# A change to a kernel

A Trainium2 kernel in raw Bass. Each change is traced through the code before it is run; then its result is given, and at the end why.

## The inputs

From the reference program:

~~~python
D_MODEL = 1024
BATCH = 1
SEQ = 1024
DEPTH = 2
N_EVEN = (DEPTH + 1) // 2
N_ODD = DEPTH // 2
NORM_EPS = 1e-5
GLA_HEADS = 4
GLA_DK = 64
GLA_DV = 128
GLA_KEY = GLA_HEADS * GLA_DK
GLA_VAL = GLA_HEADS * GLA_DV
GLA_GATE_RANK = 16
GLA_GATE_NORMALIZER = 16.0
GLA_CHUNK = 64
RWKV_HEADS = 8
RWKV_HEAD = 64
RWKV_W = RWKV_HEADS * RWKV_HEAD
RWKV_DECAY_RANK = 64
RWKV_A_RANK = 64
RWKV_LN_EPS = 64e-5
RWKV_SHIFT = 3 * RWKV_W + RWKV_DECAY_RANK + RWKV_A_RANK
MIX0 = GLA_VAL + RWKV_W
SPLIT0 = [GLA_KEY, 2 * GLA_KEY, 2 * GLA_KEY + GLA_VAL,
          2 * GLA_KEY + GLA_VAL + GLA_GATE_RANK,
          2 * GLA_KEY + GLA_VAL + GLA_GATE_RANK + RWKV_SHIFT]
IN0 = 2 * GLA_KEY + GLA_VAL + GLA_GATE_RANK + RWKV_SHIFT + MIX0
SPLIT_RWKV = [RWKV_W, 2 * RWKV_W, 3 * RWKV_W, 3 * RWKV_W + RWKV_DECAY_RANK]
SWA_Q_HEADS = 16
SWA_KV_HEADS = 4
SWA_GROUP = SWA_Q_HEADS // SWA_KV_HEADS
SWA_HEAD = 64
WINDOW = 128
ROPE_DIMS = SWA_HEAD // 4
ROPE_THETA = 500000.0
def setup_inputs(seed: int = 0) -> dict:
    key = jax.random.key(seed)
    ks = jax.random.split(key, 24)
    f32 = jnp.float32
    nrm = lambda k, s: jax.random.normal(k, s, f32)
    return {
        "x": nrm(ks[0], (BATCH, SEQ, D_MODEL)),
        "norm_w": 1.0 + 0.02 * nrm(ks[1], (DEPTH, D_MODEL)),
        "w_in0": nrm(ks[2], (N_EVEN, D_MODEL, IN0)) * D_MODEL ** -0.5,
        "gla_gk_up": nrm(ks[3], (N_EVEN, GLA_GATE_RANK, GLA_KEY)) * GLA_GATE_RANK ** -0.5,
        "gla_gk_bias": 0.1 * nrm(ks[4], (N_EVEN, GLA_KEY)),
        "gla_norm_w": 1.0 + 0.02 * nrm(ks[5], (N_EVEN, GLA_DV)),
        "rwkv_mu": jax.random.uniform(ks[6], (N_EVEN, RWKV_SHIFT), f32),
        "rwkv_w0": jax.random.uniform(ks[7], (N_EVEN, RWKV_W), f32, -4.0, 1.0),
        "rwkv_w_up": nrm(ks[8], (N_EVEN, RWKV_DECAY_RANK, RWKV_W)) * 0.5 * RWKV_DECAY_RANK ** -0.5,
        "rwkv_a0": 0.2 * nrm(ks[9], (N_EVEN, RWKV_W)),
        "rwkv_a_up": nrm(ks[10], (N_EVEN, RWKV_A_RANK, RWKV_W)) * 0.5 * RWKV_A_RANK ** -0.5,
        "rwkv_k_k": 0.85 + 0.05 * nrm(ks[11], (N_EVEN, RWKV_W)),
        "rwkv_k_a": 1.0 + 0.05 * nrm(ks[12], (N_EVEN, RWKV_W)),
        "rwkv_r_k": 0.1 * nrm(ks[13], (N_EVEN, RWKV_HEADS, RWKV_HEAD)),
        "rwkv_ln_w": 1.0 + 0.02 * nrm(ks[14], (N_EVEN, RWKV_W)),
        "rwkv_ln_b": 0.02 * nrm(ks[15], (N_EVEN, RWKV_W)),
        "w_out0": nrm(ks[16], (N_EVEN, MIX0, D_MODEL)) * MIX0 ** -0.5,
        "w_in1": nrm(ks[17], (N_ODD, D_MODEL, IN1)) * D_MODEL ** -0.5,
        "b_in1": 0.02 * nrm(ks[18], (N_ODD, SWA_QKV)),
        "attn_sinks": 0.5 * nrm(ks[19], (N_ODD, SWA_Q_HEADS)),
        "w_out1": nrm(ks[20], (N_ODD, MIX1, D_MODEL)) * MIX1 ** -0.5,
        "b_out1": 0.02 * nrm(ks[21], (N_ODD, D_MODEL)),
        "final_norm_w": 1.0 + 0.02 * nrm(ks[22], (D_MODEL,)),
    }
def setup_inputs(seed=0):
    import zlib
    import numpy as np
    out = dict(_drawn_inputs(seed))
    spreads = {}
    factors = {'gla_gk_bias': 3.512,
     'gla_norm_w': 101.02,
     'rwkv_w_up': 3.812,
     'rwkv_k_k': 71.96,
     'rwkv_k_a': 2.891,
     'rwkv_ln_w': 128.466,
     'rwkv_ln_b': 118.995,
     'b_in1': 106.64,
     'attn_sinks': 200.0,
     'b_out1': 47.891,
     'final_norm_w': 22.606,
     'rwkv_r_k': 8.0,
     'w_in1': 4.582,
     'w_out1': 4.341}
    for name, (base, spread) in spreads.items():
        noise = np.random.default_rng([zlib.crc32(name.encode()), seed]).standard_normal(out[name].shape)
        drawn = base * np.exp(spread * noise) if base else spread * noise
        out[name] = __import__('jax').numpy.asarray(drawn.astype(out[name].dtype))
    for name, factor in factors.items():
        out[name] = (out[name] * factor).astype(out[name].dtype)
    return out
~~~

## The kernel

This version passes the check below. Parts that the changes do not touch are left out, as marked.

~~~python
import math
from contextlib import ExitStack
import concourse.bass as bass
from concourse import mybir
F = mybir.dt.float32
FR = mybir.dt.float32r
I32 = mybir.dt.int32
ALU = mybir.AluOpType
ACT = mybir.ActivationFunctionType
AX = mybir.AxisListType
ds = bass.ds
P = 128
# ... lines 13 to 18 left out
HB = 512
PAIRS = 4
# ... lines 21 to 44 left out
def trunk(nc, x, w0t, wup, gkup, wout0, w1t, wv1, bv1, wout1, par, bout1, fnorm, ident_d, istack_d, bdones_d,
          maska_d, scan_d, maskd_d, maskb_d, cos_d, sin_d, band_d, out):
    root = ExitStack()
    with root:
# ... lines 49 to 53 left out
        banks = root.enter_context(nc.psum_tensor("ps", [P, 8, HB], F))
        PS = [banks[:, i, :] for i in range(8)]
        par_sb = sb("par", [P, NPAR])
        ident = sb("ident", [P, P])
# ... lines 58 to 67 left out
        rows = {n: sem("rows_" + n) for n in ("done", "added", "normed")}
# ... lines 69 to 71 left out
        def norm_transpose(rows, normed, scratch, high, low, norm_name, load=None, extra_load=None,
# ... lines 73 to 83 left out
            with nc.Block() as block:
                @block.sync
                def _(sp):
                    if rows is not None:
                        for t in range(TT):
                            sp.dma_start(rows[:, t, :], load[:, t, :]).then_inc(row_in[t], 16)
# ... lines 90 to 92 left out
                def _(pool):
# ... lines 94 to 96 left out
                def _(act):
                    act.wait_ge(eps_set, again + 1)
                    for t in range(TT if rows is not None else 0):
# ... lines 100 to 102 left out
                        act.activation(scratch, rows[:, t, :], ACT.Square, accum_out=ms[:, t:t + 1]).then_inc(squared, 1)
# ... lines 104 to 106 left out
                    for g in range(2 * TT):
                        half, k = divmod(g, KT)
                        act.wait_ge(turned, g0 + g + 1)
                        act.activation(high[:, k, half * HB:(half + 1) * HB], PS[g % 4][:], ACT.Copy,
                                       scale=col(norm_name, k)).then_inc(kept_act, 1)
                @block.vector
                def _(dve):
                    dve.memset(eps, EPS).then_inc(eps_set, 1)
                    for t in range(TT if rows is not None else 0):
# ... lines 116 to 118 left out
                        dve.tensor_scalar(normed[:, t, :], rows[:, t, :], rs[:, t:t + 1], None, ALU.mult).then_inc(scaled, 1)
                        if t == 3:
                            dve.wait_ge(const_in, 16 * 3)
                    for g in range(2 * TT):
                        half, k = divmod(g, KT)
                        cols = slice(half * HB, (half + 1) * HB)
# ... lines 125 to 129 left out
                def _(pe):
                    pe.wait_ge(const_in, 16 * 3)
                    for g in range(16):
                        half, k = divmod(g, KT)
                        if g % KT == 0 and rows is not None:
# ... lines 135 to 137 left out
                        for j in range(4):
                            last = pe.transpose(PS[g % 4][:, j * P:(j + 1) * P],
                                                normed[:, 4 * half + j, k * P:(k + 1) * P], ident[:])
# ... lines 141 to 150 left out
        with layer0:
# ... lines 152 to 162 left out
            with half1:
# ... lines 164 to 180 left out
                with nc.Block() as block:
                    @block.sync
                    def _(sp):
                        sp.dma_start(par_sb[:], par).then_inc(const_in, 16)
                        sp.dma_start(ident[:], ident_d).then_inc(const_in, 16)
# ... lines 186 to 195 left out
            with loop:
                chunks0(nc, sb, sem, loop, banks, AR, BK, VT, QK, GV, G, GG, small, ident, istack, maska_d, maskd_d,
# ... lines 198 to 204 left out
            mix_and_out_project(nc, sem, PS, AR, VT, SG, bdones, col, small,
                                x.rearrange("(t p) d -> p t d", p=P), ar_tiles, bk_tiles, H1, VQ, SQ, wo_in, row_in,
                                row_turn(), next_loads, rms, TT, rows, h1_dram, h1_out)
        layer1 = ExitStack()
        with layer1:
# ... lines 210 to 245 left out
            attend(nc, sb, sem, layer1, staged, WH, WL, KH, KL, PS, QT, KTT, V1, SG1, band, band_in, small, col, ident,
# ... lines 247 to 249 left out
            out_project(nc, sem, PS, SG1, WH, WL, WOH, WOL, QT, (BO, FN), (bout1, fnorm), small, SIN[:],
                        out.rearrange("(t p) d -> p t d", p=P), split, rms, 2 * TT, rows, row_in, turn)
def project0(nc, sem, PS, HNH, HNL, WA, WBK, WRAW, WH, WL, parts, wup_sb, xw, gk_sb, gkup, gate_row, gate_dram,
# ... lines 253 to 287 left out
    with nc.Block() as block:
        @block.sync
        def _(sp):
# ... lines 291 to 306 left out
        def _(pool):
# ... lines 308 to 319 left out
        def _(pe):
            def tile(n, par):
# ... lines 322 to 324 left out
                for h in range(2):
                    cols = slice(h * HB, (h + 1) * HB)
# ... lines 327 to 329 left out
            def low_rank(p):
# ... lines 331 to 333 left out
                for j in range(2):
                    for h in range(2):
                        last = pe.matmul(PS[4 + 2 * j + h][:], wup_sb[:, (PAIRS * j + p) * P:(PAIRS * j + p + 1) * P],
                                         xw[:, h * HB:(h + 1) * HB], start=True, stop=True)
# ... lines 338 to 343 left out
            for p in range(PAIRS):
                for j in range(3):
                    if p or j:
                        tile(3 * p + j + 1, (3 * p + j + 1) % 2)
                    if j == 1:
                        pe.wait_ge(kk_sq, p + 1)
                        pe.wait_ge(low_kept, 2 * p + 1)
                        for h in range(2):
                            last = pe.matmul(PS[4 + h][:], bdones[:], sq[:, h * HB:(h + 1) * HB], start=True, stop=True)
# ... lines 353 to 359 left out
            for j in range(GP):
                for h in range(2):
                    last = pe.matmul(PS[4 + 2 * j + h][:], gk_sb[:, j * P:(j + 1) * P], mixd[0:16, h * HB:(h + 1) * HB],
# ... lines 363 to 369 left out
        def _(act):
            def keep(n, dst, func, **kw):
                act.wait_ge(tile_done, n + 1)
                for h in range(2):
                    ins = act.activation(dst[:, h * HB:(h + 1) * HB], tile_bank[n % 2][h][:], func, **kw)
                ins.then_inc(tile_kept, 1)
            def keep_raw(n):
                if n >= 2:
                    act.wait_ge(mixed, n - 1)
                keep(n, RAW[:, n % 2, 1:T + 1], ACT.Copy)
# ... lines 380 to 383 left out
            for p in range(PAIRS):
# ... lines 385 to 388 left out
                for j, bias in enumerate(("w0", "a0")):
                    act.wait_ge(low_done, 2 * p + j + 1)
                    for h in range(2):
                        ins = act.activation((sw, sa)[j][:, h * HB:(h + 1) * HB], PS[4 + 2 * j + h][:], ACT.Sigmoid,
# ... lines 393 to 405 left out
                for h in range(2):
                    ins = act.activation(nrm[:, h * HB:(h + 1) * HB], PS[4 + h][:], ACT.Sqrt)
# ... lines 408 to 412 left out
            for h in range(2):
                ins = act.activation(mixd[0:16, h * HB:(h + 1) * HB], tile_bank[W0_GLOW % 2][h][0:16, :], ACT.Copy)
# ... lines 415 to 417 left out
            for j in range(GP):
                z = (nrm, cum)[j]
                act.wait_ge(gz_done, j + 1)
                for h in range(2):
                    ins = act.activation(z[:, h * HB:(h + 1) * HB], PS[4 + 2 * j + h][:], ACT.Identity, bias=col("gk_bias", j))
                ins.then_inc(gz_kept, 1)
            for j in range(GP):
                l = (e2, sw)[j]
                keep(W0_GLA + j, QK[:, 0, j, :], ACT.Copy, scale=GLA_SCALE)
# ... lines 427 to 436 left out
            for j in range(2, 4):
                keep(W0_GLA + j, QK[:, 1, j % 2, :], ACT.Copy)
            act.wait_ge(g_scaled, 4)
            for j in range(4):
                keep(W0_GLA + 4 + j, GV[:, j, :], ACT.Copy)
            for j in range(KT):
                if j:
                    act.wait_ge(gate_out, 16 * j)
                keep(W0_GATE + j, gate_row, ACT.Silu)
# ... lines 446 to 448 left out
        def _(dve):
# ... lines 450 to 518 left out
def chunks0(nc, sb, sem, ctx, banks, AR, BK, VT, QK, GV, G, GG, small, ident, istack, maska_d, maskd_d, maskb_d,
# ... lines 520 to 523 left out
    HEADS = 2 * PAIRS
    JOIN = LEVELS - 2
    B = C // 2
    QTR = [(e, b, slice(e * C + b * B, e * C + (b + 1) * B)) for e in range(2) for b in range(2)]
    def half(i):
        return slice(i * C, (i + 1) * C)
    def flat(b):
        return b[:].rearrange("p h t -> p (h t)")
# ... lines 532 to 541 left out
    near = buf("near", [P, LEVELS, B], I32)
    first = buf("first", [P, C], I32)
    eye = buf("eye", [P, B])
    BA = [buf(f"BA{i}", [P, 2, PAIRS, 2, C]) for i in range(2)]
    AK = [buf(f"AK{i}", [P, 2, PAIRS, 2, C]) for i in range(2)]
    TM = [shared(HEADS, B) for _ in range(JOIN + 1)]
    X, T21 = shared(HEADS, B), shared(HEADS, B)
    XT0 = shared(HEADS, C)
    XT = [buf(f"XTL{i}", [P, HEADS, C]) for i in range(2)]
    VS, KS, BT = ([buf(f"{n}{i}", [P, PAIRS, 2, C]) for i in range(2)] for n in ("VS", "KS", "BT"))
    AKV, RR, U = (buf(n, [P, HEADS, C]) for n in ("AKV", "RR", "U"))
    S = [buf(f"S{i}", [P, PAIRS, C]) for i in range(4)]
    SD = buf("SD", [P, PAIRS, C])
    KP, BP = shared(PAIRS, P), shared(PAIRS, P)
    OC, SQ = buf("OC", [P, HEADS, C]), buf("CSQ", [P, HEADS, C])
# ... lines 557 to 565 left out
    bank = [banks[:, i, :] for i in range(8)]
    PAIR, STATE = banks[:, 0:2, :], banks[:, 2:4, :]
    names = ("gate_in masks_in masks_set zeroed presets spare_zero "
             "b_prod a_prod k_prod t_prod x_prod xt_prod x12_prod as_prod u_prod m_prod akv_prod rs_prod o_prod "
             "gls_prod qs_prod go_prod turned "
             "ba_kept x0_kept ga_kept ak_kept tm_kept x_kept xt_kept t21_kept x12_kept rr_kept u_kept s_kept akv_kept "
# ... lines 572 to 584 left out
    def tokens(d, e=None, b=None):
        at = d * P + (0 if e is None else e * C) + (0 if b is None else b * B)
        return slice(at, at + (P if e is None else C if b is None else B))
    with nc.Block() as block:
        @block.sync
        def _(sp):
# ... lines 591 to 595 left out
            for h in range(2):
                n, cols = (h + 1) * ND // 2, slice(h * HB, (h + 1) * HB)
# ... lines 598 to 609 left out
        def _(pool):
# ... lines 611 to 637 left out
            def bonus(d):
                after(pool, "rs_prod", d + 1)
                r = AR[:, 1, :, tokens(d)]
                pool.tensor_tensor(r, r, BK[:, 1, :, tokens(d)], ALU.mult).then_inc(s["rk"], 1)
            pool.wait_ge(gate_out, 16 * KT)
            pool.memset(S[0][:], 0.0)
            pool.memset(GS[0][:], 0.0)
            for b in GA:
                ins = pool.memset(b[:], 0.0)
            ins.then_inc(s["zeroed"], 1)
            pool.wait_ge(s["zeroed"], 1)
            for p in range(ND + 2):
                n, o = p, p - 1
                if 0 <= o < ND:
                    decay_state(2 * o)
                if 0 <= o - 1:
                    square_output(o - 1)
                if n < ND:
                    scale_keys(KP, BK[:, 1], G, n, "k", "k_scaled")
                if 0 <= o - 1:
                    scale_output(o - 1)
                if n < ND:
                    scale_keys(BP, BK[:, 0], G, n, "b", "b_scaled")
                if 0 <= o < ND:
                    decay_state(2 * o + 1)
                    square_gla(o)
                if n < ND:
                    scale_keys(GKP, QK[:, 1], GG, n, "gk", "gk_scaled")
                if 0 <= o < ND:
                    bonus(o)
        @block.tensor
        def _(pe):
            turns = [0]
            def heads():
                return ((a, q, a * PAIRS + q) for q in range(PAIRS) for a in range(2))
            def turn(count, src):
                after(pe, "turn_kept", turns[0])
                turns[0] += 1
                for q in range(count):
                    last = pe.transpose(bank[7][:, q * P:(q + 1) * P], src(q), ident[:])
                last.then_inc(s["turned"], 1)
            def cross(d, left, done):
                for q in range(PAIRS):
                    for e in range(2):
                        for a in range(2):
                            last = pe.matmul(bank[a][half(e), q * P:(q + 1) * P], left[half(a), q, tokens(d, e)],
                                             AR[half(a), :, q, tokens(d, e)], start=True, stop=True)
                last.then_inc(s[done], 1)
            def near_and_gla(d):
                after(pe, "ba_kept", d + 1)
                after(pe, "x0_kept", d + 1)
                for q in range(PAIRS):
                    for e, b, rows in QTR:
                        for a in range(2):
                            pe.matmul(bank[a][rows, q * B:(q + 1) * B], AR[half(a), 0, q, tokens(d, e, b)],
                                      BK[half(a), 0, q, tokens(d, e, b)], start=True, stop=True)
                for j in range(GP):
                    for e in range(2):
                        for a in range(2):
                            last = pe.matmul(bank[a][half(e), P + j * C:P + (j + 1) * C], QK[half(a), 1, j, tokens(d, e)],
                                             QK[half(a), 0, j, tokens(d, e)], start=True, stop=True)
                last.then_inc(s["a_prod"], 1)
            def join(d, l):
                x = TM[0] if l == 1 else X
                if l == 1:
                    after(pe, "ga_kept", d + 1)
                else:
                    after(pe, "x_kept", JOIN * d + l - 1)
                for a, q, h in heads():
                    for e, b, rows in QTR:
                        last = pe.matmul(bank[4][rows, h * B:(h + 1) * B], BA[d % 2][rows, a, q, 0, b * B:(b + 1) * B],
                                         x[rows, h, :], start=True, stop=True)
                last.then_inc(s["t_prod"], 1)
            def extend(d, l):
                xt = XT0 if l == 1 else XT[d % 2]
                after(pe, "tm_kept", JOIN * d + l)
                if l == 1:
                    after(pe, "x12_kept", d)
                    after(pe, "spare_zero", 1)
                else:
# ... lines 718 to 724 stand in the diff
                    for e, b, rows in QTR:
                        last = pe.matmul(bank[6][rows, h * C + b * B:h * C + (b + 1) * B], TM[l][rows, h, :],
                                         xt[rows, h, b * B:(b + 1) * B], start=True, stop=True)
                last.then_inc(s["xt_prod"], 1)
            def join_halves(d):
                after(pe, "x_kept", JOIN * (d + 1))
                for a, q, h in heads():
                    for e in range(2):
                        upper, lower = QTR[2 * e][2], QTR[2 * e + 1][2]
                        last = pe.matmul(bank[4][lower, h * B:(h + 1) * B], BA[d % 2][upper, a, q, 0, B:C],
                                         X[upper, h, :], start=True, stop=True)
                last.then_inc(s["t_prod"], 1)
            def extend_halves(d):
                after(pe, "t21_kept", d + 1)
                after(pe, "xt_kept", JOIN * (d + 1))
                for a, q, h in heads():
                    for e in range(2):
                        upper, lower = QTR[2 * e][2], QTR[2 * e + 1][2]
                        last = pe.matmul(bank[6][upper, h * C + B:(h + 1) * C], T21[lower, h, :],
                                         XT[d % 2][lower, h, B:C], start=True, stop=True)
                last.then_inc(s["x12_prod"], 1)
            def read_state(d, e):
                c = 2 * d + e
                after(pe, "s_kept", c)
                if e == 0:
                    after(pe, "akv_kept", d + 1)
                for q in range(PAIRS):
                    for a in range(2):
                        last = pe.matmul(bank[2 + a][half(e), q * C:(q + 1) * C], AR[half(a), 0, q, tokens(d, e)],
                                         S[c % 4][half(a), q, :], start=True, stop=True)
                last.then_inc(s["as_prod"], 1)
            def solve(d, e):
                c = 2 * d + e
                after(pe, "x12_kept", d + 1)
                for a, q, h in heads():
                    last = pe.matmul(bank[2][half(e), h * C:(h + 1) * C], XT[d % 2][half(e), h, :], RR[half(e), h, :],
                                     start=True, stop=True)
                last.then_inc(s["u_prod"], 1)
            def add_keys(d, e):
                after(pe, "rr_kept", 2 * d + e + 1)
                for a, q, h in heads():
                    pe.matmul(bank[3][half(a), q * C:(q + 1) * C], KS[d % 2][half(e), q, a, :], VS[d % 2][half(e), q, a, :],
                              start=(q == 0), stop=False, skip_group_check=True)
            def add_solved(d, e):
                c = 2 * d + e
                after(pe, "u_kept", c + 1)
                for a, q, h in heads():
                    last = pe.matmul(bank[3][half(a), q * C:(q + 1) * C], BT[d % 2][half(e), q, a, :], U[half(e), h, :],
                                     start=False, stop=True, skip_group_check=True)
                last.then_inc(s["m_prod"], 1)
            def state_output(d):
                after(pe, "ak_kept", min(d + 2, ND))
                for q in range(PAIRS):
                    for e in range(2):
                        for a in range(2):
                            last = pe.matmul(bank[a][half(e), q * C:(q + 1) * C], AR[half(a), 1, q, tokens(d, e)],
                                             S[(2 * d + e) % 4][half(a), q, :], start=(q == 0), stop=False,
                                             skip_group_check=True)
                last.then_inc(s["rs_prod"], 1)
            def near_output(d):
                after(pe, "rs_prod", d + 1)
                for a, q, h in heads():
                    for left, right in ((AK[d % 2][:, a, q, 1, :], VS[d % 2][:, q, a, :]),
                                        (BA[d % 2][:, a, q, 1, :], U[:, h, :])):
                        for e in range(2):
                            last = pe.matmul(bank[a][half(e), q * C:(q + 1) * C], left[half(e)], right[half(e)],
                                             start=False, stop=True, skip_group_check=True)
                last.then_inc(s["o_prod"], 1)
            def key_values(d):
                after(pe, "ak_kept", d + 1)
                for a, q, h in heads():
                    for e in range(2):
                        last = pe.matmul(bank[2][half(e), h * C:(h + 1) * C], AK[d % 2][half(e), a, q, 0, :],
                                         VS[d % 2][half(e), q, a, :], start=True, stop=True)
                last.then_inc(s["akv_prod"], 1)
            def gla_state(d):
                after(pe, "ga_kept", min(d + 2, ND))
                after(pe, "o_centred", d)
                after(pe, "turn_kept", turn_no["gk", d])
                for j in range(GP):
                    for e in range(2):
                        for a in range(2):
                            last = pe.matmul(bank[e][half(a), j * P:(j + 1) * P], GKT[half(e), j, half(a)],
                                             GVT[half(e), 2 * j + a, :], start=True, stop=True)
                last.then_inc(s["gls_prod"], 1)
            def gla_state_output(d):
                after(pe, "gs_kept", 2 * d + 2)
                for j in range(GP):
                    for e in range(2):
                        for a in range(2):
                            last = pe.matmul(bank[a][half(e), j * P:(j + 1) * P], QK[half(a), 0, j, tokens(d, e)],
                                             GS[(2 * d + e) % 3][half(a), j, :], start=(j == 0), stop=False,
                                             skip_group_check=True)
                last.then_inc(s["qs_prod"], 1)
            def gla_near_output(d):
                after(pe, "qs_prod", d + 1)
                for j in range(GP):
                    for a in range(2):
                        for e in range(2):
# ... lines 824 to 829 stand in the diff
                n, o = p, p - 1
# ... lines 831 to 857 stand in the diff
                    read_state(o, 1)
# ... lines 859 to 869 stand in the diff
                        after(pe, "ga_kept", 1)
                    cross(n, BK[:, 1], "k_prod")
# ... lines 872 to 877 stand in the diff
                    extend(n, 4)
# ... lines 879 to 902 stand in the diff
        @block.vector
        def _(dve):
            def keep_cross(dst, d, prod, done):
                after(dve, prod, d + 1)
                dve.tensor_tensor(dst[d % 2][:].rearrange("p a q k t -> p a q (k t)"),
                                  PAIR.rearrange("p a (q k) -> p a q k", q=PAIRS),
                                  maska[:].rearrange("p k t -> p (k t)").unsqueeze(1).unsqueeze(1)
                                  .to_broadcast([P, 2, PAIRS, P]), ALU.mult).then_inc(s[done], 1)
            def keep_first_turned(d):
                dve.copy_predicated(XT0[:].rearrange("p (a q) t -> p a q t", a=2),
                                    first[:].unsqueeze(1).unsqueeze(1).to_broadcast([P, 2, PAIRS, C]),
                                    PAIR.rearrange("p a (q k t) -> p a q k t", q=PAIRS, k=2)[:, :, :, 0, :]
                                    ).then_inc(s["x0_kept"], 1)
            def keep_products(d):
                after(dve, "a_prod", d + 1)
                dve.copy_predicated(TM[0][:].rearrange("p (a q) t -> p a q t", a=2),
                                    near[:, 0].unsqueeze(1).unsqueeze(1).to_broadcast([P, 2, PAIRS, B]),
                                    PAIR[:, :, 0:P].rearrange("p a (q t) -> p a q t", q=PAIRS))
                dve.copy_predicated(GA[d % 2][:], maska[:, 1].unsqueeze(1).unsqueeze(1).to_broadcast([P, 2, GP, C]).bitcast(I32),
                                    PAIR[:, :, P:2 * P].rearrange("p a (j t) -> p a j t", j=GP)).then_inc(s["ga_kept"], 1)
            def keep_join(d, l):
                after(dve, "t_prod", (JOIN + 1) * d + l)
                dve.copy_predicated(TM[l][:], near[:, l].unsqueeze(1).to_broadcast([P, HEADS, B]),
                                    bank[4][:, 0:HEADS * B].rearrange("p (h t) -> p h t", h=HEADS)).then_inc(s["tm_kept"], 1)
            def right_side(d, e):
                c = 2 * d + e
                after(dve, "as_prod", c + 1)
                after(dve, "akv_kept", d + 1)
                dve.tensor_tensor(RR[half(e)].rearrange("p (a q) v -> p a (q v)", a=2), STATE[half(e), :, 0:PAIRS * C],
                                  AKV[half(e)].rearrange("p (a q) v -> p a (q v)", a=2), ALU.add).then_inc(s["rr_kept"], 1)
            def new_state(d, e):
                c = 2 * d + e
                after(dve, "m_prod", c + 1)
                after(dve, "s_decayed", c + 1)
                dve.tensor_tensor(S[(c + 1) % 4][:].rearrange("p q v -> p (q v)"), SD[:].rearrange("p q v -> p (q v)"),
                                  bank[3][:, 0:PAIRS * C], ALU.add).then_inc(s["s_kept"], 1)
            def new_gla_state(d):
                after(dve, "gls_prod", d + 1)
                for e in range(2):
                    c = 2 * d + e
                    if e:
                        dve.wait_ge(s["gs_kept"], 2 * d + 1)
                    for j in range(GP):
                        ins = dve.scalar_tensor_tensor(out=GS[(c + 1) % 3][:, j, :], in0=GS[c % 3][:, j, :],
                                                       scalar=GG[:, j, c:c + 1], in1=bank[e][:, j * P:(j + 1) * P],
                                                       op0=ALU.mult, op1=ALU.add)
                    ins.then_inc(s["gs_kept"], 1)
            def centre(d):
                after(dve, "o_prod", d + 1)
                after(dve, "o_scaled", d)
                o = PAIR[:, :, 0:PAIRS * C]
                dve.tensor_reduce(osum, o.rearrange("p a (q v) -> p a q v", q=PAIRS), AX.X, ALU.add
                                  ).then_inc(s["o_summed"], 1)
                dve.wait_ge(s["o_summed"], d + 1)
                dve.scalar_tensor_tensor(out=OC[:].rearrange("p (a q) v -> p a q v", a=2),
                                         in0=osum.rearrange("p (a q) -> p a q", a=2).unsqueeze(3).to_broadcast([P, 2, PAIRS, C]),
                                         scalar=-1.0 / C, in1=o.rearrange("p a (q v) -> p a q v", q=PAIRS),
                                         op0=ALU.mult, op1=ALU.add).then_inc(s["o_centred"], 1)
            def variance(d):
                after(dve, "o_squared", d + 1)
                dve.tensor_reduce(ovar, OQ[:], AX.X, ALU.add).then_inc(s["o_reduced"], 1)
            def invert_output(d):
                after(dve, "o_rooted", d + 1)
                dve.reciprocal(ovar, ovar).then_inc(s["o_inverted"], 1)
            def gla_norm_of(d):
                after(dve, "g_squared", d + 1)
                dve.tensor_reduce(gss, GQ, AX.X, ALU.add).then_inc(s["g_reduced"], 1)
            def scale_gla(d):
                after(dve, "g_rooted", d + 1)
                dve.reciprocal(gss, gss).then_inc(s["g_inverted"], 1)
                dve.wait_ge(s["g_inverted"], d + 1)
                dve.tensor_tensor(GO[:], GO[:], gss.unsqueeze(2).to_broadcast([P, 2 * GP, P]), ALU.mult
                                  ).then_inc(s["g_scaled"], 1)
            def gate_gla(d):
                dve.wait_ge(s["turned"], turn_no["go", d])
                if d == 0:
                    dve.wait_ge(s["gate_in"], 16)
                sg = SG[:, 0:4, tokens(d)]
                dve.scalar_tensor_tensor(out=sg, in0=bank[7][:].rearrange("p (h t) -> p h t", h=2 * GP), scalar=gla_norm,
                                         in1=sg, op0=ALU.mult, op1=ALU.mult).then_inc(s["turn_kept"], 1)
            dve.wait_ge(gate_out, 16 * KT)
            dve.memset(leps, LN_EPS)
            dve.memset(geps, EPS)
            dve.memset(bank[6][:], 0.0).then_inc(s["spare_zero"], 1)
            dve.wait_ge(s["masks_in"], 48)
            dve.tensor_tensor(near[:], maskd[:, :, 0:B], maskd[:, :, B:C], ALU.bitwise_or)
            dve.tensor_tensor(first[:], maskb[:, 0, 0, :], maskb[:, 0, 1, :], ALU.bitwise_or)
            dve.tensor_tensor(eye[:], istack[:, 0:B], istack[:, B:C], ALU.add).then_inc(s["masks_set"], 1)
            dve.wait_ge(s["masks_set"], 1)
            dve.wait_ge(s["presets"], 1)
            dve.wait_ge(s["zeroed"], 1)
            keep_cross(BA, 0, "b_prod", "ba_kept")
            keep_first_turned(0)
            keep_products(0)
            for p in range(ND + 2):
                n, o = p, p - 1
                ahead, back = n < ND, 0 <= o < ND
                if 0 <= o - 1:
                    variance(o - 1)
                if ahead:
                    keep_join(n, 1)
                if back:
                    right_side(o, 0)
                    new_gla_state(o)
                if 0 <= o - 1:
                    invert_output(o - 1)
                if ahead:
                    keep_join(n, 2)
                if back:
                    new_state(o, 0)
                if ahead:
                    keep_join(n, 3)
                if back:
                    right_side(o, 1)
                if ahead:
                    keep_cross(AK, n, "k_prod", "ak_kept")
                if back:
                    gla_norm_of(o)
                if ahead:
                    keep_join(n, 4)
                if back:
                    new_state(o, 1)
                    scale_gla(o)
                    centre(o)
                if n + 1 < ND:
                    keep_cross(BA, n + 1, "b_prod", "ba_kept")
                    keep_first_turned(n + 1)
                if back:
                    gate_gla(o)
                if n + 1 < ND:
                    keep_products(n + 1)
        @block.scalar
        def _(act):
            def keep(dst, src, done):
                act.activation(dst, src, ACT.Copy).then_inc(s[done], 1)
            def keep_turn(dst, name, d):
                act.wait_ge(s["turned"], turn_no[name, d])
                n = GP if name == "gk" else PAIRS
# ... lines 1041 to 1047 stand in the diff
                after(act, "t_prod", (JOIN + 1) * (d + 1))
                keep(flat(T21), bank[4][:, 0:HEADS * B], "t21_kept")
            def keep_x12(d):
                after(act, "x12_prod", d + 1)
                keep(XT[d % 2][:, :, B:C], bank[6][:].rearrange("p (h t) -> p h t", h=HEADS)[:, :, B:C], "x12_kept")
            def keep_solved(d, e):
                after(act, "u_prod", 2 * d + e + 1)
                keep(U[half(e)].rearrange("p h v -> p (h v)"), bank[2][half(e), :], "u_kept")
            def keep_key_values(d):
                after(act, "akv_prod", d + 1)
                keep(flat(AKV), bank[2][:], "akv_kept")
            def keep_gla(d):
                after(act, "go_prod", d + 1)
                keep(GO[:].rearrange("p (j a) v -> p a j v", a=2), PAIR[:, :, 0:GP * P].rearrange("p a (j v) -> p a j v", j=GP), "go_kept")
            def root_gla(d):
                after(act, "g_reduced", d + 1)
                act.activation(gss, gss, ACT.Sqrt, scale=1.0 / P, bias=geps).then_inc(s["g_rooted"], 1)
            def root_output(d):
                after(act, "o_reduced", d + 1)
                act.activation(ovar, ovar, ACT.Sqrt, scale=1.0 / C, bias=leps).then_inc(s["o_rooted"], 1)
            act.wait_ge(gate_out, 16 * KT)
            act.wait_ge(s["masks_set"], 1)
            for b in TM:
                act.activation(b[:], eye[:].unsqueeze(1).to_broadcast([P, HEADS, B]), ACT.Copy)
            act.activation(XT0[:], istack[:].unsqueeze(1).to_broadcast([P, HEADS, C]), ACT.Copy).then_inc(s["presets"], 1)
            for p in range(ND + 2):
                n, o = p, p - 1
                ahead, back = n < ND, 0 <= o < ND
                if 0 <= o - 1:
                    root_output(o - 1)
                if ahead:
                    keep_x(n, 1)
                if back:
                    keep_solved(o, 0)
                if ahead:
                    keep_turn(VS[n % 2][:].rearrange("p q a v -> p (q a v)"), "v", n)
                    keep_x(n, 2)
                    keep_turn(KS[n % 2][:].rearrange("p q a v -> p (q a v)"), "k", n)
                if back:
                    keep_gla(o)
                if 0 <= o - 1:
                    keep_turn(AR[:, 0, :, tokens(o - 1)], "o", o - 1)
                if ahead:
                    keep_x(n, 3)
                if back:
                    keep_solved(o, 1)
                if ahead:
                    keep_turn(BT[n % 2][:].rearrange("p q a v -> p (q a v)"), "b", n)
                    keep_x(n, 4)
                if back:
                    root_gla(o)
                if ahead:
                    keep_turn(GVT[:].rearrange("p h v -> p (h v)"), "gv", n)
                    keep_t21(n)
                    keep_key_values(n)
                    keep_x12(n)
                    keep_turn(GKT[:].rearrange("p j v -> p (j v)"), "gk", n)
def mix_and_out_project(nc, sem, PS, AR, VT, SG, bdones, col, small, x_dram, XR, W, H1, normed_rows, scratch,
                        w_in, row_in, turn, next_loads, rms, r, rows, h1_dram, h1_out):
    names = ("rk summed affine bonus chain gated")
    s = {n: sem("m_" + n) for n in names.split()}
    s.update(rms)
    s.update(rows)
    AHEAD = 3
    ms, sd, rs, eps = small[:, 0:8], small[:, 8:16], small[:, 16:24], small[:, 24:25]
    with nc.Block() as block:
        @block.sync
        def _(sp):
            sp.wait_ge(s["gated"], 2 * PAIRS)
            for t in range(TT):
                sp.dma_start(XR[:, t, :], x_dram[:, t, :]).then_inc(row_in[t], 16)
            next_loads(sp)
            for t in range(TT):
                sp.wait_ge(s["added"], t + 1)
                sp.dma_start(h1_dram[:, t, :], H1[:, t, :]).then_inc(h1_out, 16)
        @block.tensor
        def _(pe):
            def products(t, ks):
                for h in range(2):
                    for k in ks:
                        last = pe.matmul(PS[2 * (t % 4) + h][:], SG[:, k, t * P:(t + 1) * P], W[:, k, h * HB:(h + 1) * HB],
                                         start=(k == 0), stop=(k == KT - 1))
                return last
            def sums(i):
# ... lines 1132 to 1135 left out
                pe.matmul(PS[6 + i % 2][:], bdones[:], AR[:, 1, p, h * HB:(h + 1) * HB], start=True, stop=True
# ... lines 1137 to 1155 left out
        def _(act):
            for h in range(2):
                for p in range(PAIRS):
                    rk, o = (AR[:, i, p, h * HB:(h + 1) * HB] for i in (1, 0))
# ... lines 1160 to 1169 left out
        def _(dve):
# ... lines 1171 to 1175 left out
            for i in range(2 * PAIRS):
                h, p = divmod(i, PAIRS)
                cols = slice(h * HB, (h + 1) * HB)
# ... lines 1179 to 1192 left out
            for t in range(TT):
                dve.wait_ge(row_in[t], 16 * turn)
                dve.wait_ge(s["done"], t + 1)
                for h in range(2):
                    ins = dve.tensor_tensor(H1[:, t, h * HB:(h + 1) * HB], PS[2 * (t % 4) + h][:],
                                            XR[:, t, h * HB:(h + 1) * HB], ALU.add)
# ... lines 1199 to 1214 left out
def out_project(nc, sem, PS, A, AH, AL, WH, WL, R, tables, tables_dram, small, scratch, out, split, rms, r, rows,
# ... lines 1216 to 1220 left out
    s.update(rows)
    ms, sd, eps = (small[:, i:j] for i, j in ((0, 8), (8, 16), (24, 25)))
    with nc.Block() as block:
        @block.sync
        def _(sp):
# ... lines 1226 to 1232 left out
        def _(pe):
            pe.wait_ge(split, 2 * KT)
            for t in range(TT):
# ... lines 1236 to 1238 left out
                for h in range(2):
                    cols = slice(h * HB, (h + 1) * HB)
# ... lines 1241 to 1244 left out
        def _(pool):
# ... lines 1246 to 1250 left out
        def _(act):
# ... lines 1252 to 1265 left out
        def _(dve):
# ... lines 1267 to 1278 left out
            for t in range(TT):
                dve.wait_ge(s["biased"], t + 1)
                dve.wait_ge(s["done"], TT + t + 1)
                for h in range(2):
                    cols = slice(h * HB, (h + 1) * HB)
# ... lines 1284 to 1290 left out
def project_values(nc, sem, PS, HNH, HNL, WVH, WVL, BV, KTT, V1, band, band_d, band_in, rope_in, extra_pool):
    v_done, v_kept = sem("p1_v_done"), sem("p1_v_kept")
    with nc.Block() as block:
        @block.sync
        def _(sp):
            sp.dma_start(band, band_d).then_inc(band_in, 16)
        @block.gpsimd
        def _(pool):
            extra_pool(pool)
        @block.tensor
        def _(pe):
# ... lines 1302 to 1308 left out
        def _(dve):
# ... lines 1310 to 1315 left out
def project1(nc, sem, PS, HNH, HNL, W1, WH, WL, COS, SIN, SW, QT, KTT, SG1, small, w1t, col, w_in, w_turns, parts,
# ... lines 1317 to 1323 left out
    with nc.Block() as block:
        @block.sync
        def _(sp):
# ... lines 1327 to 1332 left out
        def _(pe):
            def tile(n, par, turn):
# ... lines 1335 to 1337 left out
                for h in range(2):
                    cols = slice(h * HB, (h + 1) * HB)
# ... lines 1340 to 1348 left out
        def _(pool):
# ... lines 1350 to 1361 left out
        def _(act):
            def keep(n, dst, func, **kw):
                act.wait_ge(tile_done, n + 1)
                for h in range(2):
                    ins = act.activation(dst[:, h * HB:(h + 1) * HB], PS[2 * (n % 2) + h][:], func, **kw)
                ins.then_inc(tile_kept, 1)
            act.wait_ge(bq, 1)
            for j in range(Q_TILES):
                keep(W1_Q + j, QT[:, j, :], ACT.Identity, scale=GLA_SCALE, bias=bqs[:, j:j + 1])
            for j in range(2):
                keep(W1_K + j, KTT[:, j, P:], ACT.Identity, bias=col("b_k", j))
            for j in range(KT):
                keep(W1_GATE + j, SG1[:, j, :], ACT.Silu)
        @block.vector
        def _(dve):
# ... lines 1377 to 1397 left out
def attend(nc, sb, sem, ctx, staged, QH, QL, KH, KL, PS, QT, KTT, V1, SG1, band, band_in, small, col, ident, free,
# ... lines 1399 to 1411 left out
    with nc.Block() as block:
        def after(eng, name, n, plain=False):
# ... lines 1414 to 1427 left out
        def _(sp):
# ... lines 1429 to 1440 left out
        def _(pool):
# ... lines 1442 to 1455 left out
        def _(pe):
            def scores(g, j, u):
                after(pe, "scored", g - 1)
                for a in range(2):
                    rows = slice(a * C, (a + 1) * C)
                    last = products3(pe, PS[2 * (j % 2) + a][:, 0:2 * P],
                                     lambda k: (QH[rows, u, j, :], KH[rows, u, j // 4, :]),
                                     lambda k: (QL[rows, u, j, :], KL[rows, u, j // 4, :]), 1)
                last.then_inc(s["s_prod"], 1)
            def turn_probs(t, j):
                after(pe, "exped", t + 1)
                after(pe, "pt_kept", t - 1)
                for a in range(2):
                    for b in range(2):
                        last = pe.transpose(PS[4 + j % 2][:, (2 * a + b) * P:(2 * a + b + 1) * P],
                                            PR[:, j % 2, a, b * P:(b + 1) * P], ident[:])
# ... lines 1472 to 1484 left out
            def turn_output(half, b):
                after(pe, "o_kept", half + 1)
                for j in range(HT):
                    last = pe.transpose(PS[6 + b][:, j * P:(j + 1) * P], OS[:, HT * b + j, :], ident[:])
# ... lines 1489 to 1505 left out
        def _(act):
# ... lines 1507 to 1524 left out
        def _(dve):
# ... lines 1526 to 1580 left out
def _layout(inputs):
# ... lines 1582 to 1626 left out
    ident = np.eye(P, dtype=np.float32)
# ... lines 1628 to 1653 left out
    return {
# ... lines 1655 to 1658 left out
        "ident_d": ident, "istack_d": istack, "bdones_d": bdones, "maska_d": maska, "scan_d": scanm, "maskd_d": maskd,
# ... lines 1660 to 1673 left out
~~~

## The check

Each version is built for the chip and then run in the instruction-level simulator with its race detector on. The run must end, and the outputs must be finite and agree with the reference within bounds. A version can fail by a data race, a semaphore race, a deadlock, NaN or inf, wrong values, a read of memory that it has not written, or a refusal by the build. The simulator fills memory that was never written with NaN and refuses most reads of bytes that still belong to an earlier tile.

## Change 1, to the kernel above

~~~diff
--- before.py
+++ after.py
@@ -718,7 +718,7 @@
                     after(pe, "xt_kept", JOIN * d + l - 1)
                 for a, q, h in heads():
                     for e, b, rows in QTR:
-                        last = pe.matmul(bank[5][rows, h * B:(h + 1) * B], xt[rows, h, b * B:(b + 1) * B],
+                        last = pe.matmul(bank[4][rows, (HEADS + h) * B:(HEADS + h + 1) * B], xt[rows, h, b * B:(b + 1) * B],
                                          TM[l][rows, h, :], start=True, stop=True)
                 last.then_inc(s["x_prod"], 1)
                 for a, q, h in heads():
@@ -824,6 +824,9 @@
                             last = pe.matmul(bank[a][half(e), j * P:(j + 1) * P], GA[d % 2][half(e), a, j, :],
                                              GVT[half(e), 2 * j + a, :], start=False, stop=True, skip_group_check=True)
                 last.then_inc(s["go_prod"], 1)
+            def keep_going(n=3):
+                for _ in range(n):
+                    pe.matmul(bank[5][:, HB // 2:HB // 2 + P], ident[:], ident[:], start=True, stop=True)
             cross(0, BK[:, 0], "b_prod")
             near_and_gla(0)
             for p in range(ND + 2):
@@ -831,27 +834,32 @@
                 ahead, back = n < ND, 0 <= o < ND
                 if back:
                     read_state(o, 0)
+                keep_going()
                 if ahead:
                     join(n, 1)
                 if back:
                     gla_state(o)
+                keep_going()
                 if ahead:
                     extend(n, 1)
                 if back:
                     add_keys(o, 0)
                     solve(o, 0)
+                keep_going()
                 if ahead:
                     turn(PAIRS, lambda q: VT[:, q, tokens(n)])
                     join(n, 2)
                 if back:
                     add_solved(o, 0)
                     gla_state_output(o)
+                keep_going()
                 if ahead:
                     extend(n, 2)
                     after(pe, "k_scaled", n + 1)
                     turn(PAIRS, lambda q: KP[:, q, :])
                 if back:
                     gla_near_output(o)
+                keep_going()
                 if ahead:
                     join(n, 3)
                 if back:
@@ -859,11 +867,13 @@
                 if 0 <= o - 1:
                     after(pe, "o_scaled", o)
                     turn(PAIRS, lambda q: OB[:, q].rearrange("p a v -> p (a v)"))
+                keep_going()
                 if ahead:
                     extend(n, 3)
                 if back:
                     add_keys(o, 1)
                     solve(o, 1)
+                keep_going()
                 if ahead:
                     after(pe, "go_kept", n)
                     if n == 0:
@@ -872,6 +882,7 @@
                     join(n, 4)
                 if back:
                     add_solved(o, 1)
+                keep_going()
                 if ahead:
                     after(pe, "b_scaled", n + 1)
                     turn(PAIRS, lambda q: BP[:, q, :])
@@ -879,24 +890,30 @@
                 if back:
                     after(pe, "go_kept", o + 1)
                     state_output(o)
+                keep_going()
                 if ahead:
                     turn(2 * GP, lambda q: GV[:, q, tokens(n)])
                 if back:
                     near_output(o)
+                keep_going()
                 if ahead:
                     join_halves(n)
                     key_values(n)
+                keep_going()
                 if n + 1 < ND:
                     after(pe, "ak_kept", n + 1)
                     after(pe, "o_centred", o + 1)
                     cross(n + 1, BK[:, 0], "b_prod")
+                keep_going()
                 if ahead:
                     extend_halves(n)
                 if back:
                     after(pe, "g_scaled", o + 1)
                     turn(2 * GP, lambda q: GO[:, q, :])
+                keep_going()
                 if n + 1 < ND:
                     near_and_gla(n + 1)
+                keep_going()
                 if ahead:
                     after(pe, "gk_scaled", n + 1)
                     turn(GP, lambda q: GKP[:, q, :])
@@ -1041,7 +1058,7 @@
                 keep(dst, bank[7][:, 0:n * P], "turn_kept")
             def keep_x(d, l):
                 after(act, "x_prod", JOIN * d + l)
-                keep(flat(X), bank[5][:, 0:HEADS * B], "x_kept")
+                keep(flat(X), bank[4][:, HEADS * B:2 * HEADS * B], "x_kept")
                 after(act, "xt_prod", JOIN * d + l)
                 keep(flat(XT[d % 2]), bank[6][:], "xt_kept")
             def keep_t21(d):
~~~

### Trace

1. Hunks in order.
- `extend`: the first product moves from `bank[5][rows, h*B:(h+1)*B]` to `bank[4][rows, (HEADS+h)*B:(HEADS+h+1)*B]`. The operands and the `x_prod` increment stay.
- New `keep_going(n=3)`: three matmuls of `ident` by `ident` into `bank[5][:, HB//2:HB//2+P]`, with no wait and no increment.
- Fifteen calls of it are placed between the guarded sections of the PE loop.
- `keep_x`: the ACT source moves from `bank[5][:, 0:HEADS*B]` to `bank[4][:, HEADS*B:2*HEADS*B]`. The semaphores are unchanged.

2. Shapes. `HEADS = 2 * PAIRS` = 8. The state has `[P, PAIRS, C]` with two halves of C filling P, so C = 64 and B = 32.
The moved output for h = 0 is columns 256..287, and for h = 7 it is 480..511. The bank holds 512 fp32, so it ends exactly at the edge.
`keep_x` reads 256..511, which is 256 elements into `flat(X)` = 8*32. Each `rows` of QTR is one 32-partition quadrant and all four are written for all eight heads, so nothing read is unwritten. Writer and reader name the same columns.
The filler writes columns 256..383 of bank 5: fp32, K = 128, M = 128, N = 128, inside one bank. Both operands are the same SBUF tile, which PE may read as stationary and as moving.

3. Bank 4 now has two kinds of product and two readers, DVE (`keep_join`) and ACT (`keep_x`, `keep_t21`). The Trainium skill's PSUM page says that two engines on one bank and quadrant collide even at disjoint columns, so column separation closes nothing. The semaphore chain must be followed.

4. First trip, p = 0, n = 0.
`join(0,1)` writes columns 0..255 and raises `t_prod` to 1. DVE `keep_join(0,1)` waits `t_prod` 1, reads, and raises `tm_kept` to 1.
Can `extend(0,1)` write bank 4 while DVE reads? It opens with `after(pe, "tm_kept", JOIN * d + l)` = 1, raised by that very DVE read. No overlap.
Then `x_prod` = 1 and ACT reads the upper half, making `x_kept` = 1. On PE the xt products (bank 6) and `turn` (bank 7) follow, then `join(0,2)` with `after(pe, "x_kept", JOIN * d + l - 1)` = 1. PE does not touch bank 4 during the ACT read.
DVE and ACT together? `keep_join(0,2)` needs `t_prod` 2, which `join(0,2)` raises after `x_kept` 1. Levels 2, 3 and 4 repeat this, with `x_kept` 2 and 3 guarding joins 3 and 4.

5. End of the block of levels. `extend(0,4)` waits `tm_kept` 4 (JOIN = 4, matching `(JOIN + 1) * d` products of `t_prod`) and raises `x_prod` to 4. The next bank 4 writer is `join_halves(0)`, behind `after(pe, "x_kept", JOIN * (d + 1))` = 4. Then `t_prod` = 5, ACT `keep_t21` reads columns 0..255, and `t21_kept` = 1.

6. Crossing to n = 1: `join(1,1)` waits only for `ga_kept` 2, not for `x_kept` or `t21_kept`. Could ACT still be reading bank 4? PE has earlier passed `extend_halves(0)`, which begins `after(pe, "t21_kept", d + 1)` = 1. That follows both the `keep_x(0,4)` and `keep_t21(0)` reads on ACT. Closed.
A middle trip n = 4 has `tm_kept` 17 before `extend(4,1)`, `x_kept` 17 before `join(4,2)`, and `x_kept` 20 before `join_halves(4)`. The last, n = 7, ends with `x_kept` 32 and `t21_kept` 8. At p = 8 and 9 there are no bank 4 products.

7. Written bits in bank 4: every matmul there has `start=True, stop=True`. Clearing bits leaves the data, so T products from an earlier join survive in the low columns for `keep_t21`, which reads rows that `join_halves` does not rewrite. No accumulation in bank 4 can be broken by the clear.

8. PE row tiles. The PSUM page warns that TensorE writes from different row tiles into one bank and quadrant collide. In `extend` the operands and output use the same `rows`, so each row tile has its own quadrant, as in `join`. `join_halves` goes from `upper` rows to `lower` partitions, a different pairing, and now follows `extend` into the same bank. Its `x_kept` wait means that the last `extend` product has completed and been copied. `join` to `extend` is separated by `tm_kept` likewise.

9. Filler in bank 5. Who else uses it in `chunks0`? Printed accesses are: `PAIR` 0 and 1, `STATE` 2 and 3, `bank[3]` for the state, `bank[4]`, `bank[6]`, and `bank[7]`. GLA uses `bank[e]` or `bank[a]`, both below 2. After the change no `bank[5]` reader or other writer is printed.
PE against PE is in issue order, since matmuls complete in program order by the TensorE page, and all fillers are full-array, so no row-tile pair arises.

10. Open accumulations while fillers run: bank 3 between `add_keys` and `add_solved`, and banks 0 and 1 between `state_output` and `near_output`. A filler's `start=True` clears only bank 5. Also `gla_state_output` to `gla_near_output` is in banks 0 and 1. Untouched.

11. First filler against the previous phase: `project0` has ACT reading `PS[5]`. Before the first `keep_going`, PE has passed `near_and_gla(0)`, whose `ba_kept` wait needs DVE to have begun this block, after `gate_out` 16*KT. ACT issues the gate tiles behind its earlier reads of `PS[4 + 2*j + h]`, and the gate DMAs depend on those tiles. So that read is over.
`ident` was loaded by the first block and `turn` reads it too; no printed line rewrites it.

12. Last filler at p = 9 has no increment. The next block's PE writes `PS[2 * (t % 4) + h]`, including 5, as full matmuls later in the same queue, and DVE reads `H1` sources after `done`. Program-order completion puts the fillers before that. The lines between are partly left out, but nothing printed reads bank 5 before its new write.

13. Deadlock: no wait is added, moved or removed, and fillers wait for nothing. Python scope: `n` inside `keep_going` is its own parameter, so the loop's `n` used in the lambdas is intact; `_` is local. 15 calls * 3 * 10 trips = 450 short matmuls, a modest load.

14. Weighing. The riskiest access is the `extend` write to bank 4 beside the DVE reads and the ACT read. It is closed by `after(pe, "tm_kept", JOIN * d + l)` before it, `after(pe, "x_kept", ...)` after it, and `t21_kept` across chunks. The fillers land in a bank that nobody reads. The forecast is that the check should pass, with slight doubt left for unseen lines that might touch bank 5.

Verdict before the run: it passes the check (chance of passing: 93 in 100).

### Result

The version passed the check. It also gave the right result on a Trainium2 chip.

## Why change 1 passed

A near version failed with a data race:

~~~text
PsumBankConflict: PSUM bank conflict (core 0): PE WRITE(ps) and the earlier Activation READ(ps) both use PSUM bank 5, partitions 0-31, and nothing orders them: the earlier instruction is Activation instruction #167 and engine PE is only synchronized with Activation instructions through #166.
Prior Instruction I-8744 : ACT Activation wait:S[c_x_prod]>=1 out=[dt.float32@SG_set+6144:[[8192, 128], [1, 256]]] in=[dt.float32@ps_set+2560:[[4096, 128], [1, 256]], 0, 1, 0] func=ActivationFunctionType.Copy  update:S[c_x_kept]++1
[cut]
~~~

From that version to this one:

~~~diff
--- before.py
+++ after.py
@@ -719,5 +719,5 @@
                 for a, q, h in heads():
                     for e, b, rows in QTR:
-                        last = pe.matmul(bank[5][rows, h * B:(h + 1) * B], xt[rows, h, b * B:(b + 1) * B],
+                        last = pe.matmul(bank[4][rows, (HEADS + h) * B:(HEADS + h + 1) * B], xt[rows, h, b * B:(b + 1) * B],
                                          TM[l][rows, h, :], start=True, stop=True)
                 last.then_inc(s["x_prod"], 1)
@@ -1059,5 +1059,5 @@
             def keep_x(d, l):
                 after(act, "x_prod", JOIN * d + l)
-                keep(flat(X), bank[5][:, 0:HEADS * B], "x_kept")
+                keep(flat(X), bank[4][:, HEADS * B:2 * HEADS * B], "x_kept")
                 after(act, "xt_prod", JOIN * d + l)
                 keep(flat(XT[d % 2]), bank[6][:], "xt_kept")
~~~

The added fillers wait for nothing, so `bank[5][:, HB // 2:HB // 2 + P]` is safe only if no other engine touches bank 5 meanwhile. `extend` and `keep_x` would break this most easily. With `bank[4][rows, (HEADS + h) * B:(HEADS + h + 1) * B]` and `keep(flat(X), bank[4][:, HEADS * B:2 * HEADS * B], "x_kept")`, no printed reader of bank 5 is left in `chunks0`.

The near version kept x in `bank[5][:, 0:HEADS * B]`. Its message shows the Activation read of 256 columns at `ps_set+2560`, which is bank 5 column 0, waiting for `S[c_x_prod]>=1`. The PE write is likely the `keep_going()` after `extend(0, 1)`, ahead of the `x_kept` wait in `join(0, 2)`; the PE instruction is cut. Columns 0 to 255 and 256 to 383 are disjoint, yet the message reports a conflict. The rule, from the PSUM page and the message, is bank by quadrant, not address.

Bank 4 now carries both products. DVE's read ends before `extend` by `after(pe, "tm_kept", JOIN * d + l)`. ACT's read ends before the next join by `after(pe, "x_kept", JOIN * d + l - 1)`, before `join_halves` by `after(pe, "x_kept", JOIN * (d + 1))`, and across chunks by `after(pe, "t21_kept", d + 1)`.

The trace in hindsight. The forecast was right. Steps 4 to 6 decided it for bank 4 and step 9 for bank 5; together they close the real risks. Steps 1 and 13 are false in a count: "Fifteen calls" and "15 calls * 3 * 10 trips = 450". The diff adds 14 calls, so 14 * 3 * 10 = 420 matmuls; nothing depends on it. The values C = 64, ND = 8 and JOIN = 4 are inferred, since the definitions of C, ND and the `LEVELS` in `JOIN = LEVELS - 2` are left out; the 256-element read in the message agrees with `HEADS * B`. Step 12 rested partly on left-out lines, as did the doubt in step 14 about unseen users of bank 5. The pass settles both for the simulator, and the chip run gave the right result.

To carry over. When unguarded filler matmuls are added, list every other engine's access to the filler's whole PSUM bank, not only to its columns. Where a product is moved to free that bank, follow the waits around each reader of the bank that receives it.
